# A change to a kernel

A Trainium2 kernel in raw Bass. Each change is traced through the code before it is run; then its result is given, and at the end why.

## The inputs

From the reference program:

~~~python
D_MODEL = 1024
BATCH = 1
SEQ = 512
DEPTH = 1
GRID_W = 64
CTX_LEN = 256
N_MIXERS = 2
N_A_LAYERS = (DEPTH + N_MIXERS - 1) // N_MIXERS
N_B_LAYERS = DEPTH // N_MIXERS
POOL_WINDOWS = (2, 4, 8, 16)
POOL_GROUPS = 4
POOL_GROUP_DIM = D_MODEL // POOL_GROUPS
NA_HEADS = 16
NA_HEAD_DIM = D_MODEL // NA_HEADS
WIN_H = 8
WIN_W = 16
COL_BAND = 2 * WIN_W
D_FF = 2816
CONV_W = 3
ADA_CHUNKS = 6
EPS = 1e-6
NEG_INF = -1e30
DEPTH_2 = 2
N_GDN_LAYERS = (DEPTH_2 + N_MIXERS - 1) // N_MIXERS
N_GLA_LAYERS = DEPTH_2 // N_MIXERS
CHUNK = 64
CONV_K = 4
GDN_HEADS = 8
GDN_DK = 128
GDN_DV = 256
GDN_KEY = GDN_HEADS * GDN_DK
GDN_VAL = GDN_HEADS * GDN_DV
GDN_QKV = 2 * GDN_KEY + GDN_VAL
GDN_IN = GDN_QKV + GDN_VAL + 2 * GDN_HEADS
GLA_HEADS = 4
GLA_DK = 128
GLA_DV = 256
GLA_KEY = GLA_HEADS * GLA_DK
GLA_VAL = GLA_HEADS * GLA_DV
GLA_RANK = 16
GLA_GATE_NORM = 16.0
GLA_IN = 2 * GLA_KEY + 2 * GLA_VAL + GLA_RANK
DEEP_ALPHA = (2.0 * DEPTH_2) ** 0.25
LN_EPS = 1e-5
RMS_EPS = 1e-6
def setup_inputs(seed=0):
    out = dict(first_inputs(seed))
    for name, value in second_inputs(seed + 1).items():
        if name != "x":
            out[name + "_2"] = value
    return out
def setup_inputs(seed=0):
    import zlib
    import numpy as np
    out = dict(_drawn_inputs(seed))
    spreads = {}
    factors = {'mix_pre_g': 3.259,
     'mix_post_g': 3.391,
     'ffn_pre_g': 2.707,
     'ffn_post_g': 3.387,
     'ffn_conv_b': 6.656,
     'gdn_norm_w_2': 8.0,
     'gla_b_gk_2': 6.773,
     'gla_norm_w_2': 8.0}
    for name, (base, spread) in spreads.items():
        noise = np.random.default_rng([zlib.crc32(name.encode()), seed]).standard_normal(out[name].shape)
        drawn = base * np.exp(spread * noise) if base else spread * noise
        out[name] = __import__('jax').numpy.asarray(drawn.astype(out[name].dtype))
    for name, factor in factors.items():
        out[name] = (out[name] * factor).astype(out[name].dtype)
    return out
~~~

## The kernel

This version passes the check below. Parts that the changes do not touch are left out, as marked.

~~~python
import concourse.bass as bass
from concourse import mybir
from concourse.alu_op_type import AluOpType as ALU
from contextlib import ExitStack
P = 128
T, D = 512, 1024
TT, KD = T // P, D // P
DFF = 2816
FC = DFF // P
POOL_GROUPS, POOL_WINDOWS = 4, (2, 4, 8, 16)
GDIM = D // POOL_GROUPS
BAND = P + 16
H, DK, DV = 8, 128, 256
LH = 4
UNIT = 2048
# ... lines 16 to 21 left out
UP, DOWN = 2 * DFF // UC, DFF // (UNIT // D * P)
U_UP, U_DOWN = 0, UP
U_GIN = U_DOWN + DOWN
GIN_QK, GIN_V, GIN_GATE = 2 * H * DK // UC, H * DV // UC, H * DV // UC
U_GOUT = U_GIN + GIN_QK + GIN_V + GIN_GATE
GOUT = H * DV // (2 * P)
# ... lines 28 to 33 left out
END_DOWN, END_GOUT = U_DOWN + DOWN - 1, U_GOUT + GOUT - 1
ADA_SLOTS = 6
NORM_ORDER = (("y", 0), ("y", 1), ("u", 0), ("y", 2), ("u", 1), ("y", 3), ("u", 2), ("u", 3))
NSCAL = 11
O_BANK = (6, 0, 2, 4)
GC, BSC, RK, RKI, KEG, KDS, VSC, GL, QA, QS, GLOG = range(NSCAL)
# ... lines 40 to 45 left out
def build(nc, a, out, debug=None):
    f32, f32r, u32 = mybir.dt.float32, mybir.dt.float32r, mybir.dt.uint32
    ACT = mybir.ActivationFunctionType
    KB = 1024
    ds = bass.ds
    TMP = 1280
# ... lines 52 to 59 left out
    def at(name, offset, shape, dt=f32):
        return nc.alloc_sbuf_tensor_at(name, [P, *shape], dt, offset=offset)
    ident = at("ident", CONST, [P])
    tri = at("tri", CONST + 512, [P])
# ... lines 64 to 66 left out
    ones = at("ones", CONST + 5824, [8])
    c_col = at("c_col", CONST + 5856, [KD])
    bgk_norm = at("bgk_norm", CONST + 5888, [LH + DV // P])
    scal = at("scal", CONST + 5920, [NSCAL, TT, H])
# ... lines 71 to 73 left out
    wh = at("wh", WH0, [2, UNIT], f32r)
    wl = at("wl", WL0, [2, UNIT], f32r)
# ... lines 76 to 107 left out
    wl_end = at("wl_end", TMP, [UNIT], f32r)
# ... lines 109 to 112 left out
    attn = at("attn", PH + 64 * KB, [TT, H, P])
# ... lines 114 to 123 left out
    conv_v = at("conv_v", PH + 100 * KB, [2, T])
    tinv = at("tinv", XRES0, [TT, H, P])
    turned_inv = at("turned_inv", TMP, [2, H, P])
    prods = [at("prod_a", TMP + 8 * KB, [H, P]), at("prod_b", PH + 96 * KB, [H, P])]
    diag = at("diag", TMP + 8 * KB, [32, 32])
    outer = at("outer", TMP, [1024])
# ... lines 130 to 135 stand in the diff
    ogt_l = at("ogt_l", PH + 64 * KB, [2 * H, T], f32r)
    ln_gb = at("ln_gb", PH + 96 * KB, [2, D])
    mv = at("mv", PH + 12 * KB, [TT + 1, 2])
    junk_ln = at("junk_ln", PH + 24 * KB, [D])
    centred = at("centred", PH, [2, D])
    wh_last = at("wh_last", PH + 56 * KB, [UNIT], f32r)
# ... lines 142 to 150 left out
    kd_chan = at("kd_chan", PH + 80 * KB, [LH, T])
    kd_tok = at("kd_tok", PH + 80 * KB, [LH, TT, P])
    norm_w2 = at("norm_w2", PH + 88 * KB, [DV])
    low_w = at("low_w", PH + 28 * KB, [KD, 32])
    gk_up = at("gk_up", PH + 8 * KB, [LH * DK])
    gk_low = at("gk_low", PH + 10 * KB, [T])
# ... lines 157 to 162 stand in the diff
        ps = ctx.enter_context(nc.psum_tensor("ps", [P, 8, 512], f32))
        made = {}
        def S(name):
            if name not in made:
                made[name] = ctx.enter_context(nc.semaphore(name))
            return made[name]
        raw_full = [S("raw_full0"), S("raw_full1")]
        hi_done = S("hi_done")
# ... lines 171 to 176 stand in the diff
            return ps[:, b, :].rearrange("p (h n) -> p h n", n=P)
        def halves(x, l, side):
            return x.rearrange("p h (b a n) -> p h b a n", a=2, n=1 << l)[:, :, :, side, :]
        def tok(i):
            return slice(i * P, (i + 1) * P)
        def cell(c):
            return c % TT, c // TT
        def cell_bank(m):
            return (4, 5, 7)[m % 3]
        def piece_bank(p):
            return p % 4 if p < 2 * GIN_QK else p % 3
        def act_slot(k, cols=slice(0, T)):
# ... lines 189 to 191 left out
        def w_parts(u):
            if u == END_DOWN or u == END_GOUT:
                return (wh_down if u == END_DOWN else wh_gout)[:], wl_end[:]
            return wh[:, w_slot(u), :], wl[:, w_slot(u), :]
        def first_home(h):
            return (6, 7, 4, 5)[h // 2] if h < H - 1 else 3, slice((h % 2) * DV, (h % 2 + 1) * DV)
# ... lines 198 to 207 left out
        def _(sp):
# ... lines 209 to 219 left out
            w_gin = cols(a["gdn_w_in_2"][0][:, 0:UC * (U_GOUT - U_GIN)], UC)
# ... lines 221 to 259 left out
            def gin_unit(n):
                sp.wait_ge(unit_split, U_GIN + n - 1)
# ... lines 262 to 286 left out
            with sp.Fori(0, (LIN_V + LIN_GATE) // 2) as i:
# ... lines 288 to 294 left out
            for half in range(2):
                c = slice(half * 512, half * 512 + 512)
# ... lines 297 to 300 left out
        def _(pool):
            nc.gpsimd.memset(ones[:], 1.0).then_inc(S("prepared"), 1)
            nc.gpsimd.memset(group_rows[:], 0.0).then_inc(S("prepared"), 1)
            nc.gpsimd.memset(one_col[:], 0.0).then_inc(S("prepared"), 1)
# ... lines 305 to 309 left out
            nc.gpsimd.memset(one_col[:, 32:33], 1.0).then_inc(S("prepared"), 1)
            def low(u, s, hi, lo):
                pool.wait_ge(hi_done, u + 1)
                for n in range(0, UNIT, UNIT // 4):
                    part = slice(n, n + UNIT // 4)
                    rest = nc.gpsimd.tensor_tensor(lo[:, part], raw[:, s, part], hi[:, part].bitcast(f32), ALU.subtract)
                rest.then_inc(unit_split, 1)
            def low_pair(i, crossed=False):
                for s in range(2):
                    w = 1 - s if crossed else s
                    low(i * 2 + s, s, wh[:, w, :], wl[:, w, :])
            pool.wait_ge(S("mods_done"), 3)
            nc.gpsimd.memset(g2_acc[:], 0.0).then_inc(S("g2_zero"), 1)
            low_pair(0)
            with pool.Fori(1, END_DOWN // 2) as i:
                low_pair(i)
            low(END_DOWN, 0, wh_down[:], wl_end[:])
            low(U_GIN, 1, wh[:, 0, :], wl[:, 0, :])
            low_pair(U_GIN // 2 + 1, True)
            pool.wait_ge(S("x_spilled"), 16 * TT)
            pool.wait_ge(S("turned"), 2 * TT)
            nc.gpsimd.memset(tinv[:], 0.0).then_inc(S("tinv_zero"), 1)
            with pool.Fori(U_GIN // 2 + 2, END_GOUT // 2) as i:
                low_pair(i, True)
            low(END_GOUT, 0, wh_gout[:], wl_end[:])
            low(U_LIN, 1, wh[:, 1, :], wl[:, 1, :])
            with pool.Fori(U_LIN // 2 + 1, UNITS // 2) as i:
                low_pair(i)
            pool.wait_ge(hi_done, UNITS)
            nc.gpsimd.tensor_tensor(wl_last[:], raw[:, (UNITS - 1) % 2, :], wh_last[:].bitcast(f32), ALU.subtract)\
                .then_inc(unit_split, 1)
        @block.scalar
        def _(act):
            def high(u, s, nth, w=None, used=None):
# ... lines 344 to 346 left out
                nc.scalar.activation(wh[:, s if w is None else w, :], raw[:, s, :], ACT.Copy).then_inc(hi_done, 1)
# ... lines 348 to 350 left out
            def high_end(u, hi):
                act.wait_ge(raw_full[u % 2], (u // 2 + 1) * 16)
                nc.scalar.activation(hi, raw[:, u % 2, :], ACT.Copy).then_inc(hi_done, 1)
                high(u + 1, (u + 1) % 2, (u + 1) // 2, w_slot(u + 1), u - 1)
            sums = [0]
            def scratch_free():
                if sums[0]:
                    act.wait_ge(S("squares_summed"), sums[0])
                sums[0] += 1
# ... lines 360 to 367 left out
            def parts_high(stage, tt, b):
                act.wait_ge(S("turned"), (stage + 1) * TT + tt + 1)
                nc.scalar.activation(xth[:, :, tt * P:(tt + 1) * P],
                                     bank2(b).rearrange("p (k n) -> p k n", n=P), ACT.Copy).then_inc(S("parts_hi"), 1)
            def square_sum_about(tt):
                scratch_free()
                nc.scalar.activation(junk_ln[:], xres[:, tt, :], ACT.Square, bias=mv[:, tt, 0:1], accum_out=mv[:, tt, 1:2])\
# ... lines 375 to 384 left out
            def row(dst, src, name):
                act.dma_start(dst, src.partition_broadcast(P)).then_inc(S(name), 16)
# ... lines 387 to 412 left out
            for tt in range(TT):
                nc.scalar.activation(xn[:, tt, :], xres[:, tt, :], ACT.Copy, scale=stat[:, 0, tt:tt + 1]).then_inc(S("xn_done"), 1)
            for cb in range(KD):
                act.wait_ge(S("pool_mm"), POOL_GROUPS + cb + 1)
                act.wait_ge(S("cols_done"), 4)
                nc.scalar.activation(pooled[:, cb, :], ps[:, 4 + cb % 4, :], ACT.Copy).then_inc(S("pooled_done"), 1)
# ... lines 419 to 429 left out
            def norm_scale(tt):
                act.wait_ge(S("inverse_done"), 2 + NORM_ORDER.index(("u", tt)))
                act.wait_ge(S("pool_mm"), POOL_GROUPS + KD)
                nc.scalar.activation(xn[:, tt, :], xres[:, tt, :], ACT.Copy, scale=stat[:, 2, tt:tt + 1]).then_inc(S("xn_done"), 1)
# ... lines 434 to 451 left out
            nc.scalar.activation(ada_part[:, 1, :], ps[:, 1, :], ACT.Copy).then_inc(S("ada_summed"), 1)
# ... lines 453 to 460 left out
            nc.scalar.activation(pooled[:, :, 2 * P:3 * P], bank2(4).rearrange("p (k n) -> p k n", n=P), ACT.Copy).then_inc(S("pooled_written"), 1)
            act.wait_ge(S("mods_done"), 5)
            act.wait_ge(S("pooled_written"), TT)
            for k in range(0, KD, 2):
                nc.scalar.activation(pooled[:, k + 1, :], pooled[:, k + 1, :], ACT.Identity, scale=mod_cols[:, SC2, k + 1:k + 2],
                                     bias=mod_cols[:, SH2, k + 1:k + 2]).then_inc(S("pooled_written"), 1)
                act.wait_ge(S("pooled_ready"), KD + k // 2 + 1)
                nc.scalar.activation(xth[:, k, :], pooled[:, k, :], ACT.Copy).then_inc(S("pooled_done"), 1)
                act.wait_ge(S("pooled_written"), TT + k // 2 + 1)
                nc.scalar.activation(xth[:, k + 1, :], pooled[:, k + 1, :], ACT.Copy).then_inc(S("pooled_done"), 1)
# ... lines 471 to 473 left out
            def conv_middle(i, s, sub):
                chunk = i * 2 + sub + s * FC
# ... lines 476 to 481 left out
                nc.scalar.activation(conv_out[:, s, sub, :], ps[:, 2 * s + sub, :], ACT.Identity,
                                     scale=conv_taps[:, 0, ds(chunk + 2 * FC, 1)],
                                     bias=conv_taps[:, 1, ds(chunk + 2 * FC, 1)]).then_inc(S("conv_mid"), 1)
# ... lines 485 to 504 left out
            act.dma_start(tri[:], a["consts"][:, P:2 * P]).then_inc(S("masks_in"), 16)
# ... lines 506 to 508 left out
            act.dma_start(ba_w[:, :, 0:2 * H], a["gdn_w_in_2"][0][:, UC * (U_GOUT - U_GIN):].rearrange("(k p) n -> p k n", p=P))\
                .then_inc(S("masks_in"), 16)
            with act.Fori(0, DOWN // 2 - 1) as i:
# ... lines 512 to 521 left out
            high(U_GIN + 1, (U_GIN + 1) % 2, (U_GIN + 1) // 2, w_slot(U_GIN + 1))
# ... lines 523 to 527 left out
            def high_gin(n):
                high(U_GIN + n, (U_GIN + n) % 2, (U_GIN + n) // 2, w_slot(U_GIN + n))
            def conv_first(n, sub):
                piece = 2 * n + sub
                if sub == 0:
                    act.wait_ge(S("qkv_half"), n + 1)
                else:
                    act.wait_ge(w_used, U_GIN + n + 1)
                if n >= 9:
                    act.wait_ge(S("v_turned"), 2 * (n - 8))
                act.wait_ge(S("conv_silu"), max(piece - 1, 0))
                act.wait_ge(S("cols_done"), 3)
                ch = (8, 0, 16)[min(n // 4, 2)] + 2 * (n % 4 if n < 8 else n - 8) + sub
                nc.scalar.activation(conv_v[:, sub, :], ps[:, piece_bank(piece), :], ACT.Copy,
                                     scale=gdn_taps[:, 3, ch:ch + 1]).then_inc(S("tap3"), 1)
            def silu(n, sub):
                act.wait_ge(S("qkv_conv"), 2 * n + sub + 1)
                dst = qkt[:, 1 - n // 4, 2 * (n % 4) + sub, :] if n < 8 else conv_v[:, sub, :]
                nc.scalar.activation(dst, conv_v[:, sub, :], ACT.Silu).then_inc(S("conv_silu"), 1)
            def square(n):
                act.wait_ge(S("conv_silu"), 2 * n + 2)
                nc.scalar.activation(squares[:, n], qkt[:, 1 - n // 4, 2 * (n % 4):2 * (n % 4) + 2, :], ACT.Square).then_inc(S("sq_done"), 1)
            def sums_copy(n):
# ... lines 551 to 558 stand in the diff
                if level == 6:
                    nc.scalar.activation(prods[i % 2][64:128, :, 0:64], p1[64:128, :, 0:64], ACT.Copy).then_inc(S("prod_done"), 1)
                else:
                    nc.scalar.activation(prods[i % 2][:, :, 0:32], p1[:, :, 0:32], ACT.Copy).then_inc(S("prod_done"), 1)
            act.wait_ge(S("ba_mm"), 1)
            act.wait_ge(S("parts_lo"), 1 * TT)
            nc.scalar.activation(ba_cols[:], ps[:, 3, :], ACT.Copy).then_inc(S("ba_exp"), 1)
            conv_first(0, 0)
            act.wait_ge(S("ba_ready"), 1)
            nc.scalar.activation(ba_tmp[:, 0], ba_tmp[:, 0], ACT.Exp, scale=-1.0).then_inc(S("ba_exp"), 1)
            nc.scalar.activation(ba_tmp[:, 2], ba_tmp[:, 2], ACT.Exp).then_inc(S("ba_exp"), 1)
            act.wait_ge(S("ba_exp"), 3)
            nc.scalar.activation(ba_tmp[:, 2], ba_tmp[:, 2], ACT.Ln, bias=1.0).then_inc(S("ba_exp"), 1)
# ... lines 572 to 579 stand in the diff
            silu(1, 0)
            act.wait_ge(S("gc_ready"), 1)
            nc.scalar.activation(scal[:, KEG], scal[:, GC], ACT.Exp).then_inc(S("gc_exp"), 1)
            nc.scalar.activation(scal[:, KDS], scal[:, KDS], ACT.Exp).then_inc(S("gc_exp"), 1)
            nc.scalar.activation(scal[:, GL], ps[:, 7, 96:128].rearrange("p (t h) -> p t h", h=H), ACT.Exp).then_inc(S("gc_exp"), 1)
            def second(n):
                conv_first(n, 1)
                high_gin(n + 2)
                silu(n, 1)
# ... lines 589 to 600 stand in the diff
            first(3)
            decay(2)
            decay(3)
            second(3)
            square(3)
            first(4)
            sums_copy(1)
            root(scal[:, RKI, :, 4:8])
            for n in range(4, 8):
                if n > 4:
                    first(n)
                second(n)
                square(n)
            first(8)
            second(8)
            sums_copy(2)
            first(9)
            second(9)
            root(scal[:, QS].rearrange("p t h -> p (t h)"))
            first(10)
            second(10)
            conv_first(11, 0)
            silu(11, 0)
            for i in (0, 1):
                prod_copy(i, 5)
            second(11)
            conv_first(12, 0)
            for i in (0, 1):
                prod_copy(i, 6)
            silu(12, 0)
            second(12)
            conv_first(13, 0)
            silu(13, 0)
            for i in (2, 3):
                prod_copy(i, 5)
            second(13)
            conv_first(14, 0)
            for i in (2, 3):
                prod_copy(i, 6)
            silu(14, 0)
            second(14)
            conv_first(15, 0)
            silu(15, 0)
            def first_output(h):
# ... lines 645 to 647 left out
                nc.scalar.activation(val[:, 0, h, :], ps[:, 4 + h % 2, 0:DV], ACT.Copy).then_inc(S("o_copied"), 1)
            first_output(0)
            conv_first(15, 1)
            first_output(1)
            silu(15, 1)
            for h in range(2, H):
                first_output(h)
            high_gin(17)
            def new_values(n):
                act.wait_ge(S("sv_mm"), n - H + 1)
                nc.scalar.activation(val[:, n // H, n % H, :], ps[:, 2 + n % 2, 0:DV], ACT.Copy, scale=scal[:, VSC, n // H, n % H:n % H + 1])\
                    .then_inc(S("vn_done"), 1)
            def output_copy(n):
# ... lines 661 to 663 left out
                nc.scalar.activation(val[:, n // H, n % H, :], ps[:, 4 + n % 2, DV:2 * DV], ACT.Copy).then_inc(S("o_copied"), 1)
# ... lines 665 to 680 left out
            def gate_activation(p):
                if p % 2 == 0:
                    act.wait_ge(S("gate_half"), p // 2 + 1)
                else:
                    act.wait_ge(w_used, U_GIN + GIN_QK + GIN_V + p // 2 + 1)
# ... lines 686 to 688 left out
            def gated_high(p):
                act.wait_ge(S("og_done"), p + 1)
                nc.scalar.activation(ogt_h[:, p, :], ps[:, 4 + p % 4, :], ACT.Copy).then_inc(S("ogt_hi"), 1)
# ... lines 692 to 721 left out
            nc.scalar.activation(gk_low[:], ps[:, 2, :], ACT.Copy).then_inc(S("gk_low_done"), 1)
# ... lines 723 to 730 left out
            for h in range(LH):
                act.wait_ge(S("gk_mm"), h + 1)
                nc.scalar.activation(zg[:, h, :], ps[:, 4 + h, :], ACT.Identity, bias=bgk_norm[:, h:h + 1]).then_inc(S("gk_z"), 1)
            act.wait_ge(S("gk_abs"), 1)
            nc.scalar.activation(eg2[:], eg2[:], ACT.Exp).then_inc(S("gk_exp"), 1)
            act.wait_ge(S("gk_exp"), 1)
            nc.scalar.activation(eg2[:], eg2[:], ACT.Ln, bias=1.0).then_inc(S("gk_exp"), 1)
# ... lines 738 to 740 left out
            nc.scalar.activation(eg2[:], eg2[:], ACT.Exp, scale=1.0 / GATE_NORM).then_inc(S("kd_exp"), 1)
# ... lines 742 to 747 left out
            for j in range(LIN_V + LIN_GATE):
                u = U_LIN + LIN_QK + j
                if j >= 1:
                    act.wait_ge(S("lev_diff"), j)
                    nc.scalar.activation(eg2[:], eg2[:], ACT.Exp, scale=1.0 / GATE_NORM).then_inc(S("lev_exp"), 1)
                if j == LEVELS:
                    act.wait_ge(S("lev_z"), LEVELS)
                    nc.scalar.activation(eg2[:], bg[:], ACT.Exp, scale=1.0 / GATE_NORM).then_inc(S("qe_exp"), 1)
# ... lines 756 to 783 left out
            nc.scalar.activation(wh_last[:], raw[:, (UNITS - 1) % 2, :], ACT.Copy).then_inc(hi_done, 1)
            layer_norm_sums(TT)
        @block.vector
        def _(v):
# ... lines 788 to 793 left out
            def inv_root(x, total, eps, count):
                v.wait_ge(S("squares_summed"), count)
                V.tensor_scalar(x, x, 1.0 / total, eps, ALU.mult, ALU.add).then_inc(S("mean_done"), 1)
# ... lines 797 to 802 left out
            def parts_low(stage, tt, b):
                v.wait_ge(S("parts_hi"), stage * TT + tt + 1)
                cols = slice(tt * P, (tt + 1) * P)
                V.tensor_tensor(xtl[:, :, cols], bank2(b).rearrange("p (k n) -> p k n", n=P),
                                xth[:, :, cols].bitcast(f32), ALU.subtract).then_inc(S("parts_lo"), 1)
# ... lines 808 to 833 left out
            def mod_col(j, b, which, gain=None):
                v.wait_ge(S("mod_mm"), j + 1)
                out, bias = mod_cols[:, which, :], cond_cols[:, which, :]
                if gain is None:
                    V.tensor_tensor(out, ps[:, b, 0:KD], bias, ALU.add).then_inc(S("mods_done"), 1)
                else:
                    V.scalar_tensor_tensor(out, ps[:, b, 0:KD], 1.0, bias, ALU.add, ALU.add).then_inc(S("cols_done"), 1)
# ... lines 841 to 844 left out
            def add_mixed(tt):
# ... lines 846 to 848 left out
                V.tensor_tensor(xres[:, tt, :], xres[:, tt, :], y, ALU.add).then_inc(S("x1_done"), 1)
# ... lines 850 to 858 left out
            def scale_weights(part):
# ... lines 860 to 862 left out
                V.tensor_tensor(pool_w[:, g], pool_w[:, g],
                                pool_scale_row[:].rearrange("p (g n) -> p g n", n=GDIM)[:, g].unsqueeze(2)
                                .broadcast_to([P, 2, GDIM // P, GDIM]), ALU.mult).then_inc(S("cols_done"), 1)
# ... lines 866 to 870 left out
            for cb in range(KD):
# ... lines 872 to 874 left out
                V.scalar_tensor_tensor(pooled[:, cb, :], band_sum[:, cb // 2, :], mod_cols[:, SH1, cb:cb + 1], pooled[:, cb, :],
                                       ALU.mult, ALU.add).then_inc(S("pooled_ready"), 1)
# ... lines 877 to 905 left out
            def modulated(k):
                V.tensor_scalar(pooled[:, k, :], pooled[:, k, :], mod_cols[:, SC2, k:k + 1], mod_cols[:, SH2, k:k + 1],
                                ALU.mult, ALU.add).then_inc(S("pooled_ready"), 1)
            modulated(0)
            for k in range(0, KD, 2):
                if k + 2 < KD:
                    modulated(k + 2)
                for n in (k, k + 1):
                    v.wait_ge(S("pooled_done"), 2 * KD + n + 1)
                    V.tensor_tensor(xtl[:, n, :], pooled[:, n, :], xth[:, n, :].bitcast(f32), ALU.subtract).then_inc(S("u_lo"), 1)
            def up_taps(i, s, sub):
                chunk = i * 2 + sub + s * FC
                src, dst = ps[:, 2 * s + sub, :], conv_out[:, s, sub, :]
                v.wait_ge(S("conv_mid"), i * 4 + 2 * s + sub + 1)
                V.scalar_tensor_tensor(dst[:, 1:T], src[:, 0:T - 1], conv_taps[:, 0, ds(chunk, 1)], dst[:, 1:T],
                                       ALU.mult, ALU.add).then_inc(S("conv_left"), 1)
                v.wait_ge(S("conv_left"), i * 4 + 2 * s + sub + 1)
                V.scalar_tensor_tensor(dst[:, 0:T - 1], src[:, 1:T], conv_taps[:, 1, ds(chunk, 1)], dst[:, 0:T - 1],
                                       ALU.mult, ALU.add).then_inc(S("conv_done"), 1)
# ... lines 925 to 935 left out
            def act_parts(u):
                for kk in range(2):
# ... lines 938 to 943 left out
                    V.tensor_tensor(lo, acts[:, k, :], hi.bitcast(f32), ALU.subtract).then_inc(S("act_split"), 1)
            def gate_sum(k):
                for n in range(4):
# ... lines 947 to 952 left out
                    V.scalar_tensor_tensor(part, ada[:, u % ADA_SLOTS, k, :], c_col[:, k:k + 1], part, ALU.mult, ALU.add)\
                        .then_inc(S("g2_summed"), 1)
            with v.Fori(0, 2) as i:
# ... lines 956 to 958 left out
            with v.Fori(2, 3) as i:
# ... lines 960 to 962 left out
            with v.Fori(3, 4) as i:
# ... lines 964 to 967 left out
            with v.Fori(4, UP // 2 - 1) as i:
# ... lines 969 to 984 left out
            for tt in range(TT):
# ... lines 986 to 989 left out
                V.tensor_tensor(xres[:, tt, :], xres[:, tt, :], f_scaled[:, tt, :], ALU.add).then_inc(S("x2_done"), 1)
# ... lines 991 to 995 left out
            def taps(n, sub):
# ... lines 997 to 1000 left out
                for j in (1, 2, 3):
                    if j > 1:
                        v.wait_ge(S("tap_mid"), piece * 2 + j - 1)
                    V.scalar_tensor_tensor(dst[:, j:T], src[:, 0:T - j], gdn_taps[:, 3 - j, ch:ch + 1], dst[:, j:T], ALU.mult, ALU.add)\
                        .then_inc(S("qkv_conv") if j == 3 else S("tap_mid"), 1)
            count = [0]
            def step(ins):
# ... lines 1008 to 1020 stand in the diff
                                ps[:, 6, :].rearrange("p (t c j) -> p t c j", c=4, j=32)[:, :, :, 0], EPS, None, ALU.add)\
                    .then_inc(S("mean_done"), 1)
            def query_sums():
                v.wait_ge(S("ss_mm"), 6)
                V.tensor_scalar(scal[:, QS].rearrange("p t (j c) -> p t j c", c=4),
                                ps[:, 6, :].rearrange("p (t c j) -> p t j c", c=4, j=32)[:, :, 0:2, :], EPS, None, ALU.add)\
                    .then_inc(S("mean_done"), 1)
            def key_factors(half):
                roots[0] += 1
                v.wait_ge(S("root_done"), roots[0])
                hs = slice(4 * half, 4 * half + 4)
                step(V.reciprocal(scal[:, RK, :, hs], scal[:, RKI, :, hs]))
                step(V.tensor_tensor(scal[:, VSC, :, hs], ba_tmp[:, 0, :, hs], scal[:, RK, :, hs], ALU.mult))
                step(V.scalar_tensor_tensor(scal[:, BSC, :, hs], scal[:, VSC, :, hs], -1.0, scal[:, RK, :, hs], ALU.mult, ALU.mult))
                step(V.tensor_tensor(scal[:, KDS, :, hs], scal[:, KDS, :, hs], scal[:, RK, :, hs], ALU.mult))
            def negated(c):
                i, g = cell(c)
                v.wait_ge(S("kk_mm"), c + 1)
                v.wait_ge(S("dec_exp"), i + 1)
                for h in range(4 * g, 4 * g + 4):
                    nn = V.scalar_tensor_tensor(neg[:, i, h, :], ps[:, cell_bank(8 + c), (h % 4) * P:(h % 4 + 1) * P],
                                                scal[:, BSC, i, h:h + 1], attn[:, i, h, :], ALU.mult, ALU.mult)
                nn.then_inc(S("neg_done"), 1)
            def substitute(first, last):
                for j in range(first, last - 1, -1):
# ... lines 1046 to 1049 left out
                    V.tensor_tensor(prod, diag[:, 0:j, j:j + 1].broadcast_to([P, j, n]), diag[:, j:j + 1, j + 1:32].broadcast_to([P, j, n]),
                                    ALU.mult).then_inc(S("diag_done"), 1)
                    v.wait_ge(S("diag_done"), done + 1)
                    V.tensor_tensor(diag[:, 0:j, j + 1:32], diag[:, 0:j, j + 1:32], prod, ALU.add).then_inc(S("diag_done"), 1)
            def attention(c):
                i, g = cell(c)
                v.wait_ge(S("kq_mm"), c + 1)
                for h in range(4 * g, 4 * g + 4):
                    at_ = V.scalar_tensor_tensor(attn[:, i, h, :], ps[:, cell_bank(16 + c), (h % 4) * P:(h % 4 + 1) * P],
                                                 scal[:, RK, i, h:h + 1], attn[:, i, h, :], ALU.mult, ALU.mult)
                at_.then_inc(S("attn_done"), 1)
            def values(h, half):
# ... lines 1062 to 1064 left out
                V.tensor_tensor(val[:, 2 * half:2 * half + 2, h, :], ps[:, 3, :].rearrange("p (t n) -> p t n", n=DV),
                                scal[:, RKI, 2 * half:2 * half + 2, h:h + 1].broadcast_to([P, 2, DV]), ALU.mult).then_inc(S("val_done"), 1)
# ... lines 1067 to 1085 left out
            def keys_decayed(i):
                v.wait_ge(S("ktok_mm"), i + 1)
                V.tensor_tensor(kdec[:, i], bank2(4 + 2 * (i % 2)).rearrange("p (h n) -> p h n", n=P),
                                scal[:, KDS, i, :].unsqueeze(2).broadcast_to([P, H, P]), ALU.mult).then_inc(S("kdec_done"), 1)
            def solved_first(h, n):
                v.wait_ge(S("u_mm"), h + n)
                b, c = first_home(h)
                V.tensor_tensor(val[:, 0, h:h + n, :], ps[:, b, c.start:c.start + n * DV].rearrange("p (h n) -> p h n", n=DV),
                                scal[:, VSC, 0, h:h + n].unsqueeze(2).broadcast_to([P, n, DV]), ALU.mult).then_inc(S("u_done"), 1)
            v.wait_ge(S("masks_in"), 64)
            V.tensor_scalar(mask_add[:], tri[:], -1.0, 1e30, ALU.add, ALU.mult).then_inc(S("gates_ready"), 1)
# ... lines 1097 to 1099 left out
            step(V.tensor_tensor(ba_tmp[:, 1], ba[:, :, H:2 * H], alog_dt[:, 1, :].unsqueeze(1).broadcast_to([P, TT, H]), ALU.add))
            step(V.tensor_copy(ba_tmp[:, 0], ba[:, :, 0:H]))
            V.scalar_tensor_tensor(ba_tmp[:, 2], ba_tmp[:, 1], -1.0, ba_tmp[:, 1], ALU.mult, ALU.min).then_inc(S("ba_ready"), 1)
            taps(0, 0)
            v.wait_ge(S("ba_exp"), 5)
            step(V.tensor_scalar(ba_tmp[:, 0], ba_tmp[:, 0], 1.0, None, ALU.add))
            step(V.scalar_tensor_tensor(ba_tmp[:, 3], ba_tmp[:, 1], 0.0, ba_tmp[:, 2], ALU.max, ALU.add))
            V.reciprocal(ba_tmp[:, 0], ba_tmp[:, 0]).then_inc(S("gates_ready"), 1)
            V.scalar_tensor_tensor(scal[:, GLOG], ba_tmp[:, 3], -1.0, alog_dt[:, 0, :].unsqueeze(1).broadcast_to([P, TT, H]),
                                   ALU.mult, ALU.mult).then_inc(S("glog_done"), 1)
# ... lines 1110 to 1130 stand in the diff
            taps(3, 0)
# ... lines 1132 to 1138 stand in the diff
            key_factors(1)
            negated(4)
            taps(4, 1)
            negated(5)
            negated(6)
            taps(5, 0)
            negated(7)
# ... lines 1146 to 1179 left out
            step(V.reciprocal(scal[:, QA], scal[:, QS]))
            step(V.tensor_scalar(scal[:, QS], scal[:, QA], KEY_SCALE, None, ALU.mult))
            step(V.scalar_tensor_tensor(scal[:, QA], scal[:, QA], KEY_SCALE * KEY_SCALE / DV, scal[:, QA], ALU.mult, ALU.mult))
# ... lines 1183 to 1242 left out
            def rest_of(i, h):
                m = (i - 1) * H + h
                v.wait_ge(S("ks_mm"), m + 1)
                V.scalar_tensor_tensor(val[:, i, h, :], ps[:, m % 2, 0:DV], scal[:, KEG, i, h:h + 1], val[:, i, h, :],
                                       ALU.mult, ALU.subtract, reverse1=True).then_inc(S("r_done"), 1)
# ... lines 1248 to 1269 left out
            V.tensor_scalar(coef[:, 1], coef[:, 1], EPS, None, ALU.add).then_inc(S("mean_done"), 1)
# ... lines 1271 to 1273 left out
            V.tensor_tensor(coef[:, 3], coef[:, 2], scal[:, QS], ALU.mult).then_inc(S("coef_done"), 1)
            for p in range(2 * H):
# ... lines 1276 to 1281 left out
                V.tensor_tensor(ogt_l[:, p, :], o, ogt_h[:, p, :].bitcast(f32), ALU.subtract).then_inc(S("ogt_lo"), 1)
            def layer_norm(stage, name, summed, banks, split=None, halved=None):
# ... lines 1284 to 1289 left out
                def residual_halves(tt):
# ... lines 1291 to 1297 left out
                    V.tensor_scalar(mv[:, tt, 0:1], mv[:, TT, 0:1], mv[:, TT, 1:2], -1.0 / D, ALU.add, ALU.mult).then_inc(S("ln_mean"), 1)
                def mean(tt):
                    V.tensor_scalar(mv[:, tt, 0:1], mv[:, tt, 0:1], -1.0 / D, None, ALU.mult).then_inc(S("ln_mean"), 1)
                def centre(tt):
                    own("ln_mean")
                    V.scalar_tensor_tensor(centred[:, tt % 2, :], xres[:, tt, :], mv[:, tt, 0:1], ln_gb[:, 0, :],
                                           ALU.add, ALU.mult).then_inc(S("ln_step"), 1)
                    v.wait_ge(S("squares_summed"), summed + tt + 1)
                    V.tensor_scalar(mv[:, tt, 1:2], mv[:, tt, 1:2], 1.0 / D, LN_EPS, ALU.mult, ALU.add).then_inc(S("mean_done"), 1)
                def scale(tt):
                    inverse(mv[:, tt, 1:2])
                    own("ln_step")
                    for c in (slice(0, 512), slice(512, D)) if tt == halved else (slice(0, D),):
                        V.scalar_tensor_tensor(xres[:, tt, c], centred[:, tt % 2, c], mv[:, tt, 1:2], ln_gb[:, 1, c],
                                               ALU.mult, ALU.add).then_inc(S(name + "_done"), 1)
# ... lines 1313 to 1336 left out
            V.tensor_tensor(eg2[:].rearrange("p h (t c) -> p (h t) c", c=P), b_chunk[:, :, P - 1:P].broadcast_to([P, LH * TT, P]),
                            b_chunk, ALU.subtract).then_inc(S("kd_diff"), 1)
# ... lines 1339 to 1352 left out
            for l in range(LEVELS):
# ... lines 1354 to 1361 left out
                V.tensor_tensor(e4[:, :, 1, :], b4[:, :, 1, :], mid, ALU.subtract).then_inc(S("lev_diff"), 1)
# ... lines 1363 to 1372 left out
            def gate_weight_pair(tt):
                v.wait_ge(S("lv_done"), TT * ((LIN_V + LIN_GATE) // 2 - 1) + tt + 1)
                V.tensor_tensor(gg[:, tt, LIN_GATE // 2:LIN_GATE, :], gg[:, tt, LIN_GATE // 2:LIN_GATE, :],
                                norm_w2[:].unsqueeze(1).broadcast_to([P, LIN_GATE // 2, DV]), ALU.mult).then_inc(S("lgate_done"), 1)
# ... lines 1377 to 1384 left out
            for tt in range(TT - 1):
                for h in range(LH):
# ... lines 1387 to 1391 left out
                    else:
                        v.wait_ge(S("st_done"), n - LH + 1)
                        V.scalar_tensor_tensor(states[:, tt, h, :], states[:, tt - 1, h, :], glast_exp[:, h, tt:tt + 1], kv,
                                               ALU.mult, ALU.add).then_inc(S("st_done"), 1)
# ... lines 1396 to 1412 left out
        def _(pe):
            X = nc.tensor
# ... lines 1415 to 1648 left out
            def narrow(b, w, part):
                cols = slice(part * 256, part * 256 + 256)
                for kk in range(0, KD, 4):
                    for x in (xth, xtl):
                        for c in range(4):
                            mm = X.matmul(ps[32 * c:32 * c + 32, b, cols], w[:, kk + c, :], x[:, kk + c, cols].bitcast(f32),
# ... lines 1655 to 1665 left out
            def turn_gates(mm):
                mm.then_inc(S("qkv_half"), 1)
                pe.wait_ge(S("ba_exp"), 1)
                for tt in range(TT):
                    o = 2 * H * (TT + tt)
                    mm = X.matmul(ps[:, 6, o:o + 2 * H], ba_cols[:, tok(tt)], group_sum[:], start=True, stop=True)
                mm.then_inc(S("ba_turned"), 1)
            def chunk(n, sub, *between, end=()):
                piece = 2 * n + sub
                if sub == 0:
                    pe.wait_ge(unit_split, U_GIN + n + 1)
                reused = piece - 3 if piece < 2 * GIN_QK else piece - 2
                if reused > 0:
                    pe.wait_ge(S("qkv_conv"), reused)
                mm = col_chunk(w_slot(U_GIN + n), sub, ps[:, piece_bank(piece), :],
                               lambda k: [step() for at_k, step in between if at_k == k])
                mm.then_inc(S("qkv_half") if sub == 0 else w_used, 1)
                for step in end:
                    step()
            def sums(n):
# ... lines 1686 to 1693 left out
                for u in range(first, last + 1):
                    j = (u - first) // 2
                    for sub in range(2):
                        c = 2 * (u % 2) + sub
                        mm = X.matmul(ps[32 * c:32 * c + 32, 6, :], one_col[:, 32 - j:64 - j], squares[:, u, sub, :],
                                      start=(j == 0), stop=(u + 2 > last))
                mm.then_inc(S("ss_mm"), 1)
            def turn_sums(n):
                pe.wait_ge(S("sums_copied"), n + 1)
# ... lines 1703 to 1723 stand in the diff
                    mm = X.matmul(ps[:, cell_bank(8 + c), (h % 4) * P:(h % 4 + 1) * P], qkt[:, 1, h, tok(i)], qkt[:, 1, h, tok(i)],
                                  start=True, stop=True)
                mm.then_inc(S("kk_mm"), 1)
            def keys_queries(c):
                i, g = cell(c)
                if c < 3:
# ... lines 1730 to 1733 left out
                for h in range(4 * g, 4 * g + 4):
                    mm = X.matmul(ps[:, cell_bank(16 + c), (h % 4) * P:(h % 4 + 1) * P], qkt[:, 1, h, tok(i)], qkt[:, 0, h, tok(i)],
# ... lines 1736 to 1748 left out
            def level_first(i, level):
                if level == 5:
                    if i == 0:
                        pe.wait_ge(S("attn_done"), 8)
                    elif i == 1:
                        pe.wait_ge(S("mean_done"), 1 + 2 * TT + TT + 3)
                        pe.wait_ge(S("gc_exp"), 3)
# ... lines 1756 to 1759 left out
                for h in range(H):
                    o = head2(4 + 2 * (i % 2), h)
                    if level == 6:
                        mm = X.matmul(o[64:128, 0:64], neg[0:64, i, h, 64:128], turned_inv[0:64, i % 2, h, 0:64], start=True, stop=True)
                    else:
                        for r in (slice(0, 64), slice(64, 128)):
                            k = slice(r.start, r.start + 32)
                            mm = X.matmul(o[r, 0:32], neg[k, i, h, r], turned_inv[k, i % 2, h, 0:32], start=True, stop=True)
                mm.then_inc(S("p1_mm"), 1)
            def level_second(i, level):
                n = 4 * (i // 2) + i % 2 + (3 if level == 6 else 1)
                pe.wait_ge(S("prod_done"), n)
                for h in range(H):
                    o = head2(4 + 2 * (i % 2), h)
                    if level == 6:
                        mm = X.matmul(o[0:64, 64:128], prods[i % 2][64:128, h, 0:64], tinv[64:128, i, h, 64:128], start=True, stop=True)
                    else:
                        for r in (slice(0, 64), slice(64, 128)):
                            m, n = slice(r.start, r.start + 32), slice(r.start + 32, r.stop)
                            mm = X.matmul(o[m, n], prods[i % 2][r, h, 0:32], tinv[r, i, h, n], start=True, stop=True)
# ... lines 1780 to 1785 left out
            def solve_first(h):
# ... lines 1787 to 1791 left out
                X.matmul(ps[:, b, c], tinv[:, 0, h, :], val[:, 0, h, :], start=True, stop=True).then_inc(S("u_mm"), 1)
            def do(f, *args):
                return lambda: f(*args)
            def both(f, i, *level):
                return lambda: (f(i, *level), f(i + 1, *level))
            def outputs(i, h):
# ... lines 1798 to 1800 left out
                elif n - 2 < H:
# ... lines 1802 to 1805 left out
                if i == 0:
                    pe.wait_ge(S("u_done"), min(h // 2 + 1, 4) + h // (H - 1))
                    pe.wait_ge(S("attn_done"), 8)
                    X.matmul(o[:, 0:DV], attn[:, i, h, :], val[:, i, h, :], start=True, stop=True).then_inc(S("o_mm"), 1)
                else:
                    pe.wait_ge(S("vn_done"), n - H + 1)
                    X.matmul(o[:, 0:DV], qkt[:, 0, h, tok(i)], state[:, h, :], start=True, stop=True)
                    X.matmul(o[:, DV:2 * DV], attn[:, i, h, :], val[:, i, h, :], start=True, stop=True).then_inc(S("o_mm"), 1)
                if i < TT - 1:
                    if n >= 2:
                        pe.wait_ge(S("s_done"), n - 1)
                    pe.wait_ge(S("kdec_done"), i + 1)
                    X.matmul(ps[:, 6 + n % 2, 0:DV], kdec[:, i, h, :], val[:, i, h, :], start=True, stop=True).then_inc(S("kv_mm"), 1)
            first_unit(U_GIN, 0, turn_x2, beta_gate, turn_gates)
            glog = scal[:, GLOG].rearrange("p t h -> p (t h)")
            def gate_sums():
                pe.wait_ge(S("glog_done"), 1)
# ... lines 1823 to 1834 stand in the diff
            chunk(5, 0, (3, do(keys_keys, 5)), (6, do(keys_keys, 6)))
            chunk(5, 1, (3, do(keys_keys, 7)))
            chunk(6, 0)
            chunk(6, 1)
            chunk(7, 0)
            chunk(7, 1)
            chunk(8, 0, (3, do(keys_queries, 0)), (6, do(keys_queries, 1)))
            chunk(8, 1, (3, do(keys_queries, 2)), end=[do(sums, 2)])
            chunk(9, 0, end=[do(turn_values, 0, 0)])
            chunk(9, 1, (3, do(turn_values, 0, 1)), (6, do(turn_sums, 2)), end=[do(keys_queries, 3)])
            chunk(10, 0, (3, do(keys_queries, 4)), (6, do(turn_values, 1, 0)), end=[do(turn_values, 1, 1)])
            chunk(10, 1, (3, do(keys_queries, 5)), (6, do(keys_queries, 6)), end=[do(keys_queries, 7)])
            chunk(11, 0, (6, do(turn_values, 2, 0)), end=[do(turn_values, 2, 1)])
            chunk(11, 1, (4, both(level_first, 0, 5)), end=[both(level_second, 0, 5)])
            chunk(12, 0, (6, do(turn_values, 3, 0)), end=[do(turn_values, 3, 1), both(level_first, 0, 6)])
            chunk(12, 1, (4, both(level_second, 0, 6)), end=[both(turn_keys_of, 0)])
            chunk(13, 0, (7, do(turn_values, 4, 0)), end=[do(turn_values, 4, 1)])
            chunk(13, 1, (4, both(level_first, 2, 5)), end=[both(level_second, 2, 5)])
            chunk(14, 0, (6, do(turn_values, 5, 0)), end=[do(turn_values, 5, 1), both(level_first, 2, 6)])
            chunk(14, 1, (4, both(level_second, 2, 6)), end=[do(turn_keys_of, 2)])
            chunk(15, 0, (4, both(solve_first, 0)), (6, do(turn_values, 6, 0)), end=[do(turn_values, 6, 1), both(solve_first, 2)])
            chunk(15, 1, (2, both(solve_first, 4)), (4, do(solve_first, 6)), (7, do(outputs, 0, 0)))
            def read_state(n):
# ... lines 1858 to 1863 left out
                X.matmul(ps[:, m % 2, 0:DV], qkt[:, 1, h, tok(i)], state[:, h, :], start=True, stop=True).then_inc(S("ks_mm"), 1)
            def solve_state(n):
# ... lines 1866 to 1871 left out
                X.matmul(ps[:, 2 + m % 2, 0:DV], tinv[:, i, h, :], val[:, i, h, :], start=True, stop=True).then_inc(S("sv_mm"), 1)
# ... lines 1873 to 1889 left out
            def token_unit(slot, j, midway=None):
                whk = wh[:, slot, :].rearrange("p (k n) -> p k n", n=2 * UC)
                wlk = wl[:, slot, :].rearrange("p (k n) -> p k n", n=2 * UC)
# ... lines 1893 to 1941 left out
            for h in range(LH):
                X.matmul(ps[:, 4 + h, :], gk_up[:, h * DK:(h + 1) * DK], gk_low[:], start=True, stop=True).then_inc(S("gk_mm"), 1)
# ... lines 1944 to 2079 left out
~~~

## The check

Each version is built for the chip and then run in the instruction-level simulator with its race detector on. The run must end, and the outputs must be finite and agree with the reference within bounds. A version can fail by a data race, a semaphore race, a deadlock, NaN or inf, wrong values, a read of memory that it has not written, or a refusal by the build. The simulator fills memory that was never written with NaN and refuses most reads of bytes that still belong to an earlier tile.

## Change 1, to the kernel above

~~~diff
--- before.py
+++ after.py
@@ -130,6 +130,7 @@
     sum_rows = at("sum_rows", TMP + 4 * KB, [T])
     one_col = at("one_col", TMP + 12 * KB + 512, [64])
     mask_add = at("mask_add", TMP + 12 * KB, [P])
+    gc_turned = at("gc_turned", TMP + 14 * KB + 512, [P])
     junk_o = at("junk_o", TMP + 13 * KB + 512, [DV])
     coef = at("coef", CONST + 4608, [4, TT, H])
     ogt_h = at("ogt_h", PH + 32 * KB, [2 * H, T], f32r)
@@ -157,6 +158,7 @@
     junk_g = at("junk_g", PH + 95 * KB, [DV])
     states = at("states", PH, [TT - 1, LH, DV])
     x_spill = nc.dram_tensor("x_spill", (T, D), f32).ap()
+    gc_rows = nc.dram_tensor("gc_rows", (TT * H, P), f32).ap()
     diag_in = nc.dram_tensor("diag_in", (4, TT * H, 32, 32), f32).ap()
     diag_out = nc.dram_tensor("diag_out", (4, TT * H, 32, 32), f32).ap()
     with ExitStack() as ctx:
@@ -171,6 +173,7 @@
         unit_split = S("unit_split")
         w_used = S("w_used")
         ada_full = [S(f"ada_full{s}") for s in range(ADA_SLOTS)]
+        gc_read = [S("gc_read0"), S("gc_read1")]
         def bank2(b):
             return ps[:, b:b + 2, :].rearrange("p b n -> p (b n)")
         def heads4(b):
@@ -551,8 +554,10 @@
                 act.wait_ge(S("ss_mm"), 2 * n + 1)
                 nc.scalar.activation(sum_rows[:], ps[:, 6, :], ACT.Copy).then_inc(S("sums_copied"), 1)
             def decay(i):
-                act.wait_ge(S("dec_diff"), 2 * i + 2)
-                nc.scalar.activation(attn[:, i], attn[:, i], ACT.Exp).then_inc(S("dec_exp"), 1)
+                act.wait_ge(gc_read[i // 2], 16)
+                for h in range(H):
+                    dd = nc.scalar.activation(attn[:, i, h, :], attn[:, i, h, :], ACT.Exp, bias=scal[:, QA, i, h:h + 1])
+                dd.then_inc(S("dec_diff"), 1)
             def prod_copy(i, level):
                 act.wait_ge(S("p1_mm"), 4 * (i // 2) + i % 2 + 1 + (2 if level == 6 else 0))
                 p1 = bank2(4 + 2 * (i % 2)).rearrange("p (h n) -> p h n", n=P)
@@ -572,8 +577,17 @@
             act.wait_ge(S("alog_in"), 48)
             nc.scalar.activation(alog_dt[:, 0, :], alog_dt[:, 0, :], ACT.Exp).then_inc(S("ba_exp"), 1)
             silu(0, 0)
+            act.wait_ge(S("gc_mm"), 1)
+            nc.scalar.activation(gc_turned[0:TT * H, :], ps[0:TT * H, 7, 128:256], ACT.Copy).then_inc(S("gc_turned"), 1)
+            act.wait_ge(S("gc_turned"), 1)
+            act.dma_start(gc_rows, gc_turned[0:TT * H, :]).then_inc(S("gc_written"), 16)
             conv_first(0, 1)
             high_gin(2)
+            act.wait_ge(S("gc_written"), 16)
+            for half in range(2):
+                q = slice(half * TT * H // 2, (half + 1) * TT * H // 2)
+                act.dma_start(attn[:, 2 * half:2 * half + 2].rearrange("p t h c -> p (t h c)"),
+                              gc_rows[q, :].rearrange("q c -> (q c)").partition_broadcast(P)).then_inc(gc_read[half], 16)
             silu(0, 1)
             square(0)
             conv_first(1, 0)
@@ -589,12 +603,14 @@
             def first(n):
                 conv_first(n, 0)
                 silu(n, 0)
-            second(1)
+            conv_first(1, 1)
+            high_gin(3)
+            decay(0)
+            decay(1)
+            silu(1, 1)
             square(1)
             first(2)
             sums_copy(0)
-            decay(0)
-            decay(1)
             second(2)
             square(2)
             root(scal[:, RKI, :, 0:4])
@@ -1008,13 +1024,10 @@
                 count[0] += 1
                 ins.then_inc(S("vec_step"), 1)
                 v.wait_ge(S("vec_step"), count[0])
-            def dec(c):
-                i, g = c // 2, c % 2
-                v.wait_ge(S("gcrow_mm"), c + 1)
-                for h in range(4 * g, 4 * g + 4):
-                    dd = V.scalar_tensor_tensor(attn[:, i, h, :], ps[:, cell_bank(c), (h % 4) * P:(h % 4 + 1) * P], scal[:, GC, i, h:h + 1],
-                                                mask_add[:], ALU.subtract, ALU.min)
-                dd.then_inc(S("dec_diff"), 1)
+            def masked(i):
+                v.wait_ge(S("dec_diff"), i + 1)
+                V.copy_predicated(attn[:, i], mask_add[:].bitcast(u32).unsqueeze(1).broadcast_to([P, H, P]),
+                                  one_col[:, 0:1].unsqueeze(1).broadcast_to([P, H, P])).then_inc(S("dec_exp"), 1)
             def key_sums(half):
                 v.wait_ge(S("ss_mm"), 2 * half + 2)
                 V.tensor_scalar(scal[:, RKI, :, 4 * half:4 * half + 4],
@@ -1110,21 +1123,16 @@
             taps(0, 1)
             v.wait_ge(S("gc_mm"), 1)
             step(V.tensor_copy(scal[:, GC], th(ps[:, 7, 64:96])))
+            step(V.tensor_scalar(scal[:, QA], scal[:, GC], -1.0, None, ALU.mult))
             V.tensor_tensor(scal[:, KDS], th(ps[:, 7, 96:128]), scal[:, GC], ALU.subtract).then_inc(S("gc_ready"), 1)
             taps(1, 0)
             v.wait_ge(S("gates_ready"), 1)
-            dec(0)
-            dec(1)
             taps(1, 1)
-            dec(2)
-            dec(3)
             taps(2, 0)
-            dec(4)
-            dec(5)
+            masked(0)
+            masked(1)
             taps(2, 1)
             key_sums(0)
-            dec(6)
-            dec(7)
             v.wait_ge(S("gc_exp"), 3)
             v.wait_ge(S("gates_ready"), 2)
             key_factors(0)
@@ -1132,7 +1140,9 @@
             negated(0)
             negated(1)
             taps(3, 1)
+            masked(2)
             negated(2)
+            masked(3)
             negated(3)
             taps(4, 0)
             key_sums(1)
@@ -1703,21 +1713,11 @@
                 for tt in range(TT):
                     mm = turn(ps[:, 6, tok(tt)], sum_rows[:, tok(tt)])
                 mm.then_inc(S("ss_mm"), 1)
-            def gc_row(c):
-                i, g = c // 2, c % 2
-                if c == 2:
-                    pe.wait_ge(S("gc_exp"), 3)
-                if c >= 3:
-                    pe.wait_ge(S("dec_diff"), c - 2)
-                for h in range(4 * g, 4 * g + 4):
-                    mm = X.matmul(ps[:, cell_bank(c), (h % 4) * P:(h % 4 + 1) * P], scal[:, GLOG, i, h:h + 1].broadcast_to([P, P]), tri[:],
-                                  start=True, stop=True)
-                mm.then_inc(S("gcrow_mm"), 1)
             def keys_keys(c):
                 i, g = cell(c)
-                if c < 3:
-                    pe.wait_ge(S("dec_diff"), c + 6)
-                else:
+                if c == 0:
+                    pe.wait_ge(S("gc_exp"), 3)
+                elif c >= 3:
                     pe.wait_ge(S("neg_done"), c - 2)
                 pe.wait_ge(S("conv_silu"), 4 * g + 4)
                 for h in range(4 * g, 4 * g + 4):
@@ -1823,12 +1823,13 @@
                 pe.wait_ge(S("masks_in"), 64)
                 pe.wait_ge(S("prepared"), 1)
                 X.matmul(ps[:, 7, 64:96], tri[:], glog, start=True, stop=True)
-                X.matmul(ps[:, 7, 96:128], ones[:, 0:1].broadcast_to([P, P]), glog, start=True, stop=True).then_inc(S("gc_mm"), 1)
+                X.matmul(ps[:, 7, 96:128], ones[:, 0:1].broadcast_to([P, P]), glog, start=True, stop=True)
+                X.matmul(ps[0:TT * H, 7, 128:256], glog, tri[:], start=True, stop=True).then_inc(S("gc_mm"), 1)
             chunk(1, 0, (3, gate_sums))
-            chunk(1, 1, (3, do(gc_row, 0)), (6, do(gc_row, 1)))
-            chunk(2, 0, (3, do(gc_row, 2)), (6, do(gc_row, 3)))
-            chunk(2, 1, (3, do(gc_row, 4)), (4, do(sums, 0)), (6, do(gc_row, 5)), end=[do(turn_sums, 0)])
-            chunk(3, 0, (3, do(gc_row, 6)), (6, do(gc_row, 7)))
+            chunk(1, 1)
+            chunk(2, 0)
+            chunk(2, 1, end=[do(sums, 0)])
+            chunk(3, 0, (4, do(turn_sums, 0)))
             chunk(3, 1, (3, do(keys_keys, 0)), (6, do(keys_keys, 1)))
             chunk(4, 0, (3, do(keys_keys, 2)), (6, do(keys_keys, 3)))
             chunk(4, 1, (2, do(sums, 1)), (4, do(keys_keys, 4)), (6, do(turn_sums, 1)))
~~~

### Trace

1. The diff, in order.
 - New SBUF tile `gc_turned` at TMP+14.5 KiB, 512 B. New DRAM tensor `gc_rows` [32, 128]. New semaphores `gc_read0/1`, `gc_turned`, `gc_written`.
 - `decay(i)` on ScalarE becomes eight `Exp` with bias `scal[:, QA, i, h]`, incrementing `dec_diff`.
 - ScalarE copies bank 7 columns 128:256 to `gc_turned`, spills it, and loads it into `attn` broadcast over partitions.
 - `second(1)` is opened up around `decay(0)`, `decay(1)`.
 - `dec` becomes `masked` (`copy_predicated`), incrementing `dec_exp`.
 - VectorE writes QA = -GC; `dec` calls go and `masked` calls come in.
 - `gc_row` and its waits go; `keys_keys` waits change; `gate_sums` gains a third matmul; `sums(0)` and `turn_sums(0)` move.

2. Space. `junk_o` runs from TMP+13.5 to 14.5 KiB (256 x 4 B), so `gc_turned` starts at its end. `one_col` ends at TMP+12.75 KiB and `prod_a` at TMP+12 KiB. What else lies at TMP+14.5 KiB is in left-out lines.

3. New matmul: `X.matmul(ps[0:TT * H, 7, 128:256], glog, tri[:])`. The stationary operand is [128, 32] and the moving one [128, 128], so the output is 32 x 128 in one bank. Row t*8+h, column c holds sum_k glog[k,t,h]*tri[k,c], the value `gc_row` gave. Its start flag clears only bits, per the PSUM page of the Trainium skill, and the neighbours in bank 7 are finished single matmuls, so columns 64:128 keep their data.

4. Do ScalarE and VectorE read bank 7 together? Both wait `gc_mm` >= 1, and the Trainium skill's PSUM page counts even two reads of one bank and quadrant as a collision. ScalarE order: read bank 7, wait `gc_turned` 1, spill, `conv_first(0, 1)`. VectorE order: `taps(0, 1)`, then `v.wait_ge(S("gc_mm"), 1)`, then the GC copy. `taps(0, 1)` accumulates onto the `conv_v` half that `conv_first(0, 1)` produces with `tap3`; its opening wait is left out, but that dependency is the purpose of `tap3`. With it the ScalarE read ends first. The later GL read waits `gc_ready`, after VectorE's KDS read.

5. Can ScalarE's wait on `gc_mm` deadlock? `gate_sums` runs inside `chunk(1, 0)`, which needs unit U_GIN+1. Its `high` was issued before. For piece 2, `reused` is -1, so there is no tap wait. `glog_done` needs `ba_exp` 5, whose ScalarE increments all precede, plus `taps(0, 0)`, fed by `conv_first(0, 0)`. No cycle.

6. DRAM round trip. The spill increments `gc_written` by 16 and `act.wait_ge(S("gc_written"), 16)` precedes both loads, as DMA needs. Rows 0:16 are 2048 floats, equal to `attn[:, 0:2]` = 2x8x128; rows 16:32 fill the other half. Order (t h c) matches row t*8+h. Each half has its own semaphore, and `decay` waits 16 on `gc_read[i // 2]`, for i = 0,1 then 2,3.

7. `attn` is now written before `taps(1, 0)` instead of after it. Earlier tenants of PH+64..80 KiB lie in left-out declarations. The write still follows `gc_mm`, hence the completed gate projection.

8. Bias. QA is written by `step(...)` before `gc_ready`; ScalarE waits `gc_ready` 1 before KEG, well ahead of `decay(0)`. The next printed write to QA, `V.reciprocal(scal[:, QA], ...)`, comes after `masked(3)`, which needs `dec_diff` 4. The bias is a [128,1] fp32 operand, which ScalarE accepts.

9. Semaphore counts. `dec_diff` goes 1..4 from ScalarE; `masked(i)` waits i+1. `dec_exp` goes 1..4 from VectorE; `negated(c)` waits c%4+1. `negated(0)` and `(1)` follow masks 0 and 1; `negated(2)` follows `masked(2)`; `negated(3)` follows `masked(3)`. These hold.

10. Removed waits on PE. `keys_keys(0)` uses `cell_bank(8)` = 7 and waits `gc_exp` 3, whose third increment is the GL read; the GC, KDS and `gc_turned` reads lie before it. `keys_keys(1)` and `(2)` use banks 4 and 5, which `gc_row(0)` and `gc_row(1)` formerly wrote earlier without a wait. `keys_keys(3)` uses bank 7 and waits `neg_done` 1. Did the `dec_diff` waits also protect bank 6 for `sums(0)`? The squares it reads follow `conv_silu`, which follows `taps(0, 0)`, which follows VectorE's reads of `ba`. That covers it.

11. Moved sums. ScalarE `sums_copy(0)` follows `first(2)` and waits `ss_mm` 1, from the end of `chunk(2, 1)`. That chunk waits `qkv_conv` 2 and follows `chunk(2, 0)`, which waits for unit 2, already served. `turn_sums(0)` in `chunk(3, 0)` waits `sums_copied` 1 and needs unit 3, served by `high_gin(3)`, and `qkv_conv` 3, served by `taps(1, 0)`. `key_sums(0)` then proceeds. ScalarE `root` follows `second(2)`, whose `silu(2, 1)` needs `taps(2, 1)`, placed before `key_sums(0)`. No cycle.

12. Mask operands. `mask_add` is (tri-1)*1e30: +0 bits where tri is 1, nonzero where tri is 0. The bitcast to u32 selects the tri = 0 entries and writes `one_col[:, 0:1]`, which is 0.0 (only column 32 is set to 1). Pool's memset precedes every `unit_split` that feeds this chain. All operands start at partition 0. The lifetime of `mask_add` grows to `masked(3)`; no printed tile covers TMP+12 KiB.

13. Values. The old order was subtract, `ALU.min` with the mask, then `Exp`, so masked entries entered `Exp` as -1e30 and gave 0. The new order applies `Exp` to gc[c]-gc[p] everywhere. For c < p this is positive, since GLOG = softplus times a negative factor makes gc fall with the token.

14. How large? One cell spans 128 tokens, so at c=0, p=127 the exponent is the sum of 127 gates. fp32 exp overflows above about 88.7, an average gate magnitude of 0.70. softplus(0) is already 0.693, times exp(A_log), which is 1 or more for usual draws. The gate projection reads `turn_x2`, residual rows enlarged by post gains of about 3.39, so large softplus values are likely. The drawn A_log, dt bias and weights are not printed, so this is probable, not certain.

15. What becomes of an inf? `masked` overwrites exactly the c < p entries with 0.0, by copy and not by multiplication, so no NaN follows and the outputs would be finite. However, ScalarE has written inf into `attn` first, which counts where a run is held to finite values on the way. The old min before the exponential prevented this.

16. Weighing. Ordering, banks and counts close on the printed lines, apart from hidden neighbours of `gc_turned` and `attn`. The standing fault is the unmasked `Exp` in `decay(0)`, which probably produces inf in the lower triangle before the mask arrives. If the finite check looks only at outputs, the version should pass. The forecast leans to inf on the way.

Verdict before the run: it produces NaN or inf (chance of passing: 44 in 100).

### Result

The version produced NaN or inf.

~~~text
NonfiniteError: dt.float32@attn_99_set+896:[[4096, 128], [1, 128]]_acted has 3049 nonfinite elements, 18.609619140625%
~~~

## Trying a fix

Steps 13 to 15 found this fault. Offset 896 is 7 * 128, so the `attn` view is head 7 of cell 0, written by `decay(0)`; 3049 of its 128 x 128 elements are nonfinite, 18.6 percent. The mask must precede `Exp`, with both `masked` pairs moved earlier to avoid deadlock.

~~~diff
--- before.py
+++ after.py
@@ -555,8 +555,8 @@
                 nc.scalar.activation(sum_rows[:], ps[:, 6, :], ACT.Copy).then_inc(S("sums_copied"), 1)
             def decay(i):
-                act.wait_ge(gc_read[i // 2], 16)
+                act.wait_ge(S("dec_diff"), i + 1)
                 for h in range(H):
                     dd = nc.scalar.activation(attn[:, i, h, :], attn[:, i, h, :], ACT.Exp, bias=scal[:, QA, i, h:h + 1])
-                dd.then_inc(S("dec_diff"), 1)
+                dd.then_inc(S("dec_exp"), 1)
             def prod_copy(i, level):
                 act.wait_ge(S("p1_mm"), 4 * (i // 2) + i % 2 + 1 + (2 if level == 6 else 0))
@@ -1026,7 +1026,7 @@
                 v.wait_ge(S("vec_step"), count[0])
             def masked(i):
-                v.wait_ge(S("dec_diff"), i + 1)
+                v.wait_ge(gc_read[i // 2], 16)
                 V.copy_predicated(attn[:, i], mask_add[:].bitcast(u32).unsqueeze(1).broadcast_to([P, H, P]),
-                                  one_col[:, 0:1].unsqueeze(1).broadcast_to([P, H, P])).then_inc(S("dec_exp"), 1)
+                                  mask_add[:].unsqueeze(1).broadcast_to([P, H, P])).then_inc(S("dec_diff"), 1)
             def key_sums(half):
                 v.wait_ge(S("ss_mm"), 2 * half + 2)
@@ -1129,7 +1129,7 @@
             v.wait_ge(S("gates_ready"), 1)
             taps(1, 1)
-            taps(2, 0)
             masked(0)
             masked(1)
+            taps(2, 0)
             taps(2, 1)
             key_sums(0)
@@ -1138,10 +1138,10 @@
             key_factors(0)
             taps(3, 0)
+            masked(2)
+            masked(3)
             negated(0)
             negated(1)
             taps(3, 1)
-            masked(2)
             negated(2)
-            masked(3)
             negated(3)
             taps(4, 0)
~~~

Masked entries become -1e30 before `Exp`, so they give 0, and kept exponents are about zero or below. `masked(0)` now needs only `conv_first(1, 1)`, and `masked(2)` only `first(3)`, both ahead of their `decay`; `negated` again waits ScalarE's `dec_exp`. The risk is a second fault that the early stop hid: the unseen neighbours of `gc_turned`, the earlier tenants of `attn`, or a PSUM order in left-out lines. A pass is likely. Chance of passing: 77 in 100.

The patched version passed the check.

The pass confirms that masking before `Exp` removes the inf; the patched version was not run on a chip. The patch cures the fault and keeps the change. "needs only `conv_first(1, 1)`" is false: `masked(0)` also waits for `gc_read[0]`. For "`masked(2)` only `first(3)`", `gc_read[1]` and the earlier `key_sums(0)` waits count too. In "head 7 of cell 0" the 0 is the token tile `i`; by `cell(c)`, head 7 of that tile belongs to cell 4.

## Why change 1 failed

The deciding rule is that the result of a ScalarE `activation` must be finite when it is written, even if a later instruction replaces it; it comes from the message and the check. Before the change, `dec` took `ALU.min` with `mask_add` before `Exp`, so masked entries entered it at -1e30 and gave 0.

By the code, `copy_predicated` in the failing version replaces exactly the c < p entries with 0.0 before `negated` multiplies, so on a chip the inf would likely be harmless. That is not run.

The trace in hindsight. The forecast before the run was right. Steps 13 to 15 decided it: the mask moved behind the exponential, 88.7/127 is about 0.70 per gate, and the inf exists before the overwrite. Step 14's size of the gates was a guess, since A_log and the weights are not printed, and its "post gains of about 3.39" are the printed factors on gains whose draws are not printed; the result settles that the exponent passes the limit. It also settles the doubt in step 16 whether intermediate values are checked. Steps 2, 4 and 7 rested on left-out lines, namely the neighbours of `gc_turned`, the opening wait of `taps` and the earlier tenants of `attn`. The patched version keeps `gc_turned`, the DRAM round trip and the PE wait changes, which supports their closure in the simulator only. Step 16 names only the first and the last of these, so its "close on the printed lines" is too wide. Step 7 is false as worded: the loads into `attn` are issued before `conv_first(1, 0)`, and so before `taps(1, 0)`, but only `gc_read` marks when `attn` has been written. Step 15's finite outputs are not run.

To carry over. When a change moves a causal mask from before an exponential of cumulative-gate differences to after it, work out the sign and size of the exponent in the masked half, because the checker rejects an inf that a later copy would overwrite.
